# Order of the deferred spatial-gating and transpose work in the step queue that runs beneath the key and query projections

A Trainium2 kernel in Tile, reviewed for correctness before it was run.

## The reference

~~~python
import math
import jax, jax.numpy as jnp
from jax import lax
import numpy as np
D_MODEL = 2048
BATCH = 1
SEQ = 256
DEPTH = 1
MEM_LEN = 256
EPS = 1e-6
SG_CHUNK = 128
SG_GROUPS = 8
SG_WIDTH = D_MODEL // 2
SG_GROUP_DIM = SG_WIDTH // SG_GROUPS
GLA_HEADS = 4
GLA_DK = D_MODEL // 2
GLA_DV = D_MODEL
GLA_HEAD_K = GLA_DK // GLA_HEADS
GLA_HEAD_V = GLA_DV // GLA_HEADS
GLA_GATE_RANK = 16
GLA_TAU = 16.0
GLA_CHUNK = 64
GLA_LOG_DECAY_MIN = -1.0
XA_HEADS = 4
XA_HEAD_DIM = 128
XA_WIDTH = XA_HEADS * XA_HEAD_DIM
D_FF = 5632
CONV_WIDTH = 3
IN_SPLITS = (2 * SG_WIDTH, GLA_DK, GLA_DK, GLA_DV, GLA_DV, GLA_GATE_RANK, D_MODEL, D_MODEL)
N_IN = 2 * SG_WIDTH + 2 * GLA_DK + 2 * GLA_DV + GLA_GATE_RANK + 2 * D_MODEL
kernel_name = 'hybrid_sgmlp_gla_xattn_convffn_block'
def rmsnorm(x, g):
    xf = x.astype(jnp.float32)
    y = xf * lax.rsqrt(jnp.mean(xf * xf, axis=-1, keepdims=True) + EPS)
    return (y * g.astype(jnp.float32)).astype(x.dtype)
def layernorm(x, g, b):
    xf = x.astype(jnp.float32)
    mu = jnp.mean(xf, axis=-1, keepdims=True)
    xc = xf - mu
    y = xc * lax.rsqrt(jnp.mean(xc * xc, axis=-1, keepdims=True) + EPS)
    return (y * g.astype(jnp.float32) + b.astype(jnp.float32)).astype(x.dtype)
def spatial_gating(u, v, w_s, b_s):
    B, S, _ = v.shape
    n = S // SG_CHUNK
    vc = v.reshape(B, n, SG_CHUNK, SG_GROUPS, SG_GROUP_DIM)
    causal = jnp.tril(jnp.ones((SG_CHUNK, SG_CHUNK), dtype=bool))
    w = jnp.where(causal[None], w_s, 0).astype(v.dtype)
    s = jnp.einsum('gts,bnsge->bntge', w, vc) + b_s.T.astype(v.dtype)[None, None, :, :, None]
    return u * s.reshape(B, S, SG_WIDTH)
def gla_chunked(q, k, v, log_a):
    B, S, H, dk = q.shape
    dv = v.shape[-1]
    n = S // GLA_CHUNK
    def to_chunks(t):
        return t.astype(jnp.float32).reshape(B, n, GLA_CHUNK, H, t.shape[-1]).transpose(1, 0, 3, 2, 4)
    qc = to_chunks(q) * (dk ** -0.5)
    kc = to_chunks(k)
    vc = to_chunks(v)
    bcum = jnp.cumsum(to_chunks(log_a), axis=3)
    b_last = bcum[:, :, :, -1:, :]
    q_in = qc * jnp.exp(bcum)
    k_in = kc * jnp.exp(-bcum)
    k_st = kc * jnp.exp(b_last - bcum)
    causal = jnp.tril(jnp.ones((GLA_CHUNK, GLA_CHUNK), dtype=bool))
    attn = jnp.where(causal, jnp.einsum('nbhcd,nbhsd->nbhcs', q_in, k_in), 0.0)
    o_intra = jnp.einsum('nbhcs,nbhse->nbhce', attn, vc)
    def step(state, xs):
        q_c, k_c, v_c, dec = xs
        o = jnp.einsum('bhcd,bhde->bhce', q_c, state)
        state = state * dec[:, :, 0, :, None] + jnp.einsum('bhcd,bhce->bhde', k_c, v_c)
        return state, o
    init = jnp.zeros((B, H, dk, dv), jnp.float32)
    _, o_inter = lax.scan(step, init, (q_in, k_st, vc, jnp.exp(b_last)))
    o = o_intra + o_inter
    return o.transpose(1, 0, 3, 2, 4).reshape(B, S, H, dv).astype(v.dtype)
def token_mixer(h, w_in, sg_ln_g, sg_ln_b, sg_w, sg_b, gla_w_gate2, gla_b_gate, gla_norm_g,
                w_proj_a, w_proj_b, w_out):
    B, S, _ = h.shape
    idx = [int(i) for i in np.cumsum(IN_SPLITS)[:-1]]
    z = h @ w_in
    z_sg, q, k, v, og, g_lr, m_a, m_b = jnp.split(z, idx, axis=-1)
    z_sg = jax.nn.gelu(z_sg, approximate=False)
    u, vs = jnp.split(z_sg, 2, axis=-1)
    y_a = spatial_gating(u, layernorm(vs, sg_ln_g, sg_ln_b), sg_w, sg_b)
    gate_logit = (g_lr @ gla_w_gate2 + gla_b_gate).astype(jnp.float32)
    log_a = jnp.maximum(jax.nn.log_sigmoid(gate_logit) / GLA_TAU, GLA_LOG_DECAY_MIN)
    o = gla_chunked(q.reshape(B, S, GLA_HEADS, GLA_HEAD_K), k.reshape(B, S, GLA_HEADS, GLA_HEAD_K),
                    v.reshape(B, S, GLA_HEADS, GLA_HEAD_V), log_a.reshape(B, S, GLA_HEADS, GLA_HEAD_K))
    o = rmsnorm(o, gla_norm_g) * jax.nn.silu(og.reshape(B, S, GLA_HEADS, GLA_HEAD_V))
    y_b = o.reshape(B, S, GLA_DV)
    merged = jax.nn.sigmoid(m_a) * (y_a @ w_proj_a) + jax.nn.sigmoid(m_b) * (y_b @ w_proj_b)
    return merged @ w_out
def memory_cross_attention(h, mem_n, wq, wk, wv, wo):
    B, S, _ = h.shape
    M = mem_n.shape[1]
    q = (h @ wq).reshape(B, S, XA_HEADS, XA_HEAD_DIM)
    k = (mem_n @ wk).reshape(B, M, XA_HEADS, XA_HEAD_DIM)
    v = (mem_n @ wv).reshape(B, M, XA_HEADS, XA_HEAD_DIM)
    s = jnp.einsum('bshd,bmhd->bhsm', q, k).astype(jnp.float32) * (XA_HEAD_DIM ** -0.5)
    p = jax.nn.softmax(s, axis=-1).astype(v.dtype)
    o = jnp.einsum('bhsm,bmhd->bshd', p, v).reshape(B, S, XA_WIDTH)
    return o @ wo
def conv_ffn(h, w_up, conv_w, conv_b, w_down):
    hid = h @ w_up
    rhs = conv_w[:, None, :].astype(hid.dtype)
    hid = lax.conv_general_dilated(hid, rhs, window_strides=(1,), padding=[(CONV_WIDTH - 1, 0)],
                                   dimension_numbers=('NWC', 'WIO', 'NWC'),
                                   feature_group_count=2 * D_FF) + conv_b.astype(hid.dtype)
    gate, up = jnp.split(hid, 2, axis=-1)
    return (jax.nn.gelu(gate, approximate=True) * up) @ w_down
def setup_inputs(seed: int = 0) -> dict:
    key = jax.random.key(seed)
    ks = jax.random.split(key, 32)
    f32 = jnp.float32
    def nrm(k, shape, scale):
        return jax.random.normal(k, shape, f32) * scale
    def gain(k, shape):
        return 1.0 + 0.1 * jax.random.normal(k, shape, f32)
    L, D = DEPTH, D_MODEL
    return {
        'x': nrm(ks[0], (BATCH, SEQ, D), 1.0),
        'mem': nrm(ks[1], (BATCH, MEM_LEN, D), 1.0),
        'pre_norm_mix': gain(ks[2], (L, D)),
        'w_in': nrm(ks[3], (L, D, N_IN), D ** -0.5),
        'sg_ln_g': gain(ks[4], (L, SG_WIDTH)),
        'sg_ln_b': nrm(ks[5], (L, SG_WIDTH), 0.02),
        'sg_w': nrm(ks[6], (L, SG_GROUPS, SG_CHUNK, SG_CHUNK), SG_CHUNK ** -0.5),
        'sg_b': gain(ks[7], (L, SG_GROUPS, SG_CHUNK)),
        'gla_w_gate2': nrm(ks[8], (L, GLA_GATE_RANK, GLA_DK), GLA_GATE_RANK ** -0.5),
        'gla_b_gate': nrm(ks[9], (L, GLA_DK), 0.1),
        'gla_norm_g': gain(ks[10], (L, GLA_HEAD_V)),
        'w_proj_a': nrm(ks[11], (L, SG_WIDTH, D), SG_WIDTH ** -0.5),
        'w_proj_b': nrm(ks[12], (L, GLA_DV, D), GLA_DV ** -0.5),
        'w_out': nrm(ks[13], (L, D, D), D ** -0.5),
        'post_norm_mix': gain(ks[14], (L, D)),
        'pre_norm_xa': gain(ks[15], (L, D)),
        'mem_norm_g': gain(ks[16], (L, D)),
        'xa_wq': nrm(ks[17], (L, D, XA_WIDTH), D ** -0.5),
        'xa_wk': nrm(ks[18], (L, D, XA_WIDTH), D ** -0.5),
        'xa_wv': nrm(ks[19], (L, D, XA_WIDTH), D ** -0.5),
        'xa_wo': nrm(ks[20], (L, XA_WIDTH, D), XA_WIDTH ** -0.5),
        'post_norm_xa': gain(ks[21], (L, D)),
        'pre_norm_ffn': gain(ks[22], (L, D)),
        'ffn_w_up': nrm(ks[23], (L, D, 2 * D_FF), D ** -0.5),
        'ffn_conv_w': nrm(ks[24], (L, CONV_WIDTH, 2 * D_FF), CONV_WIDTH ** -0.5),
        'ffn_conv_b': nrm(ks[25], (L, 2 * D_FF), 0.02),
        'ffn_w_down': nrm(ks[26], (L, D_FF, D), D_FF ** -0.5),
        'post_norm_ffn': gain(ks[27], (L, D)),
    }
def reference(x, mem, pre_norm_mix, w_in, sg_ln_g, sg_ln_b, sg_w, sg_b, gla_w_gate2, gla_b_gate,
              gla_norm_g, w_proj_a, w_proj_b, w_out, post_norm_mix, pre_norm_xa, mem_norm_g,
              xa_wq, xa_wk, xa_wv, xa_wo, post_norm_xa, pre_norm_ffn, ffn_w_up, ffn_conv_w,
              ffn_conv_b, ffn_w_down, post_norm_ffn):
    for l in range(DEPTH):
        h = rmsnorm(x, pre_norm_mix[l])
        y = token_mixer(h, w_in[l], sg_ln_g[l], sg_ln_b[l], sg_w[l], sg_b[l], gla_w_gate2[l],
                        gla_b_gate[l], gla_norm_g[l], w_proj_a[l], w_proj_b[l], w_out[l])
        x = x + rmsnorm(y, post_norm_mix[l])
        h = rmsnorm(x, pre_norm_xa[l])
        m = rmsnorm(mem, mem_norm_g[l])
        y = memory_cross_attention(h, m, xa_wq[l], xa_wk[l], xa_wv[l], xa_wo[l])
        x = x + rmsnorm(y, post_norm_xa[l])
        h = rmsnorm(x, pre_norm_ffn[l])
        y = conv_ffn(h, ffn_w_up[l], ffn_conv_w[l], ffn_conv_b[l], ffn_w_down[l])
        x = x + rmsnorm(y, post_norm_ffn[l])
    return x
_drawn_inputs = setup_inputs
def setup_inputs(seed=0):
    import zlib
    import numpy as np
    out = dict(_drawn_inputs(seed))
    spreads = {}
    factors = {'sg_ln_b': 7.495, 'gla_b_gate': 2.765, 'ffn_conv_b': 4.082}
    for name, (base, spread) in spreads.items():
        noise = np.random.default_rng([zlib.crc32(name.encode()), seed]).standard_normal(out[name].shape)
        drawn = base * np.exp(spread * noise) if base else spread * noise
        out[name] = __import__('jax').numpy.asarray(drawn.astype(out[name].dtype))
    for name, factor in factors.items():
        out[name] = (out[name] * factor).astype(out[name].dtype)
    return out
~~~

## The kernel before

This version deadlocked:

~~~text
DeadlockException: Deadlock detected!
Tile ya_1_0_1146 (needed by I-1147, InstTensorScalarPtr from kernel.py::396) is waiting for a slot of tag 'ya' of pool 'sg' (bufs=2); all of that tag's slots are held by ya_0_0_1078, ya_0_1_1108.
Tile yat_0_0_1209 (needed by I-1210, InstMatmult from kernel.py::181) is waiting for a slot of tag 'aux' of pool 'psum' (bufs=2); all of that tag's slots are held by sps_1_0_1141, sps_1_1_1171.
Tile KT_2_1518 (needed by I-1578, InstTensorTensor from kernel.py::440) is waiting for a slot of tag 'KT' of pool 'qkp' (bufs=2); all of that tag's slots are held by KT_0_1049, KT_1_1311.
Tile QT_2_1517 (needed by I-1626, InstTensorTensor from kernel.py::440) is waiting for a slot of tag 'QT' of pool 'qkp' (bufs=2); all of that tag's slots are held by QT_0_1048, QT_1_1310.
Tile tq_1671 (needed by I-1672, InstActivation from kernel.py::436) is waiting for a slot of tag 'tq' (without tag= or offset=, a tile's tag is its name) of pool 'qkp' (bufs=2); all of that tag's slots are held by tq_1575, tq_1623.
Tile v_0_0_1954 (needed by I-1962, InstMatmult from kernel.py::87) is waiting for a slot of tag 'mm' of pool 'psum' (bufs=6); all of that tag's slots are held by k_5_1628, k_6_1726, k_7_1835, q_5_1676, q_6_1787, q_7_1883.
[cut]
~~~

~~~python
import math
from contextlib import ExitStack
from functools import partial
import numpy as np
import concourse.bass as bass
import concourse.tile as tile
from concourse import mybir
from concourse._compat import with_exitstack
F32 = mybir.dt.float32
F32R = mybir.dt.float32r
AF = mybir.ActivationFunctionType
ALU = mybir.AluOpType
AX = mybir.AxisListType
P = 128
S = 256
NT = S // P
D = 2048
KD = D // P
SGW = 1024
SGG = 8
H = 4
DK = 1024
DV = 2048
HV = DV // H
XW = 512
FF = 5632
KF = FF // P
NJ = 2 * KF
EPS = 1e-6
UW = 2048
HW = 1024
C_MIX, C_XA, C_MEM, C_FFN = 0, KD, 2 * KD, 3 * KD
C_CB = 4 * KD
C_CW = C_CB + NJ
C_SGB = C_CW + 3 * NJ
N_COLS = C_SGB + SGG
K_ID, K_M0, K_M1 = 0, P, 3 * P
N_CONST = 5 * P
@with_exitstack
def block_kernel(ctx: ExitStack, tc: tile.TileContext, a, out):
    nc = tc.nc
    def pool(stack, name, bufs=1, space=None, side=None):
        kw = {"space": space} if space is not None else {}
        if side is not None:
            kw["side"] = side
        return stack.enter_context(tc.tile_pool(name=name, bufs=bufs, **kw))
    const = pool(ctx, "const")
    wpool = pool(ctx, "wpool")
    psum = pool(ctx, "psum", 1, bass.MemoryType.PSUM)
    stat = pool(ctx, "stat", 4)
    cols = const.tile([P, N_COLS], F32, name="cols")
    kst = const.tile([P, N_CONST], F32, name="kst")
    neg_half = const.tile([P, 2], F32, name="neg_half")
    ones = const.tile([P, P], F32, name="ones")
    nc.gpsimd.memset(neg_half, -0.5)
    nc.gpsimd.memset(ones, 1.0)
    ident = kst[:, K_ID:K_ID + P]
    def mm_psum(name):
        return psum.tile([P, 512], F32, tag="mm", bufs=6, name=name)
    def aux_psum(name):
        return psum.tile([P, 512], F32, tag="aux", bufs=2, name=name)
    later = []
    def step():
        if later:
            later.pop(0)()
    def flush():
        while later:
            step()
    def split_half(raw, p=None, bufs=4):
        p = wpool if p is None else p
        hi = p.tile([P, HW], F32R, tag="hi", bufs=bufs, name="hi")
        lo = p.tile([P, HW], F32R, tag="lo", bufs=bufs, name="lo")
        nc.scalar.copy(out=hi, in_=raw)
        nc.vector.tensor_tensor(out=lo, in0=raw, in1=hi.bitcast(F32), op=ALU.subtract)
        return hi, lo
    def load_raw(src):
        raw = wpool.tile([P, UW], F32, tag="raw", bufs=3, name="raw")
        nc.sync.dma_start(out=raw, in_=src)
        return [raw[:, i * HW:(i + 1) * HW] for i in range(UW // HW)]
    def pieces(w, n, nu):
        for u in range(nu):
            for half in load_raw(w[n, u]):
                yield split_half(half)
    def tok_mm(ps, xT, k, t, wh, wl, first, last):
        xh = xT[:, k, 0, t * P:(t + 1) * P]
        xl = xT[:, k, 1, t * P:(t + 1) * P]
        nc.tensor.matmul(ps, xh, wh, start=first, stop=False)
        nc.tensor.matmul(ps, xl, wh, start=False, stop=False)
        nc.tensor.matmul(ps, xh, wl, start=False, stop=last)
    def tok_block(w, n, xT, K, name, srcs=None):
        ps = [mm_psum(f"{name}_{n}_{t}") for t in range(NT)]
        kp = HW // 512
        for i, (hi, lo) in enumerate(srcs if srcs is not None else pieces(w, n, K * 512 // UW)):
            for kk in range(kp):
                k = i * kp + kk
                c = slice(kk * 512, (kk + 1) * 512)
                for t in range(NT):
                    tok_mm(ps[t], xT, k, t, hi[:, c], lo[:, c], k == 0, k == K - 1)
            if i > 0:
                step()
        return ps
    def feat_piece(ps, xT, i, hi, lo):
        kp = HW // P
        for kk in range(kp):
            k = i * kp + kk
            c = slice(kk * P, (kk + 1) * P)
            big = (ps, hi[:, c], xT[:, k, :, :])
            small = (ps[:, S:2 * S], lo[:, c], xT[:, k, 0, :])
            if k < KD - 1:
                nc.tensor.matmul(*big, start=k == 0, stop=False)
                nc.tensor.matmul(*small, start=False, stop=False)
            else:
                nc.tensor.matmul(*small, start=False, stop=False)
                nc.tensor.matmul(*big, start=False, stop=True)
    def feat_block(w, j, xT, name):
        ps = mm_psum(f"{name}_{j}")
        for i, (hi, lo) in enumerate(pieces(w, j, KD * P // UW)):
            feat_piece(ps, xT, i, hi, lo)
            step()
        return ps
    def feat_pair(w, js, xT, name, gains):
        pss = [mm_psum(f"{name}_{j}") for j in js]
        raws = [load_raw(w[j, 0]) for j in js]
        for _ in range(4):
            next(gains)
        for i in range(UW // HW):
            for ps, raw in zip(pss, raws):
                feat_piece(ps, xT, i, *split_half(raw[i]))
                next(gains, None)
                next(gains, None)
        return pss
    def rstd_of(ss, scale, name, out_=None):
        ms = stat.tile([P, 1], F32, tag="ms", name=f"ms_{name}")
        nc.vector.tensor_scalar(out=ms, in0=ss, scalar1=scale, scalar2=EPS, op0=ALU.mult, op1=ALU.add)
        r = stat.tile([P, 1], F32, tag="rs", name=f"rs_{name}") if out_ is None else out_
        nc.gpsimd.tensor_tensor(out=r, in0=ms, in1=neg_half[:, 0:1], op=ALU.pow)
        return r
    def row_rstd(xs, p, name, junk_of=None):
        rs = []
        for t in range(NT):
            ss4 = stat.tile([P, 4], F32, tag="ss4", name=f"ss4_{name}_{t}")
            for n in range(4):
                junk = junk_of(t, n) if junk_of else p.tile([P, 512], F32, tag="junk", bufs=2, name=f"jk_{name}")
                src = xs(t, n) if callable(xs) else xs[t][:, n * 512:(n + 1) * 512]
                nc.scalar.activation(out=junk, in_=src, func=AF.Square, accum_out=ss4[:, n:n + 1])
            ss = stat.tile([P, 1], F32, tag="ss", name=f"ss_{name}_{t}")
            nc.vector.reduce_sum(out=ss, in_=ss4, axis=AX.X)
            r = const.tile([P, 1], F32, name=f"r_{name}_{t}")
            rs.append(rstd_of(ss, 1.0 / D, f"{name}_{t}", r))
        return rs
    def row_bcast(rs, dst, name):
        tp = aux_psum(f"rb_{name}")
        for t in range(NT):
            dg = stat.tile([P, P], F32, tag="dg", bufs=2, name=f"dg_{name}_{t}")
            nc.vector.tensor_scalar_mul(dg, ident, rs[t])
            nc.tensor.matmul(tp[:, t * P:(t + 1) * P], ones, dg, start=True, stop=True)
        nc.scalar.copy(out=dst, in_=tp[:, 0:S])
    def split_psum(dst_hi, dst_lo, src, scale=None):
        if scale is None:
            nc.scalar.copy(out=dst_hi, in_=src)
            nc.vector.tensor_tensor(out=dst_lo, in0=src, in1=dst_hi.bitcast(F32), op=ALU.subtract)
        else:
            nc.scalar.activation(out=dst_hi, in_=src, func=AF.Copy, scale=scale)
            nc.vector.scalar_tensor_tensor(
                out=dst_lo, in0=src, scalar=scale, in1=dst_hi.bitcast(F32), op0=ALU.mult, op1=ALU.subtract)
    def gain_steps(xs, c0, dst, name):
        for k2 in range(KD // 2):
            tp = mm_psum(f"ntp_{name}_{k2}")
            for kk in range(2):
                for t in range(NT):
                    k = 2 * k2 + kk
                    nc.tensor.transpose(tp[:, (kk * NT + t) * P:(kk * NT + t + 1) * P], xs(t, k), ident)
            for kk in range(2):
                k = 2 * k2 + kk
                split_psum(dst[:, k, 0, :], dst[:, k, 1, :], tp[:, kk * S:(kk + 1) * S],
                           scale=cols[:, c0 + k:c0 + k + 1])
            yield
    def transp_split(src, t, dst, k0, name):
        tp = aux_psum(name)
        for i in range(4):
            nc.tensor.transpose(tp[:, i * P:(i + 1) * P], src[:, i * P:(i + 1) * P], ident)
        tv = tp.rearrange("p (k c) -> p k c", k=4)
        split_psum(dst[:, k0:k0 + 4, 0, t * P:(t + 1) * P], dst[:, k0:k0 + 4, 1, t * P:(t + 1) * P], tv)
    def load_tok(src, p, tag, name, bufs=2):
        ts = []
        for t in range(NT):
            x = p.tile([P, D], F32, tag=tag, bufs=bufs, name=f"{name}_{t}")
            nc.sync.dma_start(out=x, in_=src[t * P:(t + 1) * P, :])
            ts.append(x)
        return ts
    def bcast(p, src, n, tag, name):
        b = p.tile([P, n], F32, tag=tag, name=name)
        nc.sync.dma_start(out=b, in_=src.partition_broadcast(P))
        return b
    def post_norm(w, xT, K, xs, gbc, ygs, p, name, tail, wp=None, done=None, hook=None):
        nu = K * 512 // UW
        kp = HW // 512
        ss4 = [stat.tile([P, 4], F32, tag="ss4", name=f"ss4_{name}_{t}") for t in range(NT)]
        part = {}
        def leave(ps, n, t):
            sl = slice(n * 512, (n + 1) * 512)
            def square():
                junk = p.tile([P, 512], F32, tag="junk", bufs=2, name=f"jk_{name}")
                nc.scalar.activation(out=junk, in_=ps, func=AF.Square, accum_out=ss4[t][:, n:n + 1])
            def gain():
                nc.vector.tensor_tensor(out=ygs[t][:, sl], in0=ps, in1=gbc[:, sl], op=ALU.mult)
            for f in (square, gain) if t == 0 or n in tail else (gain, square):
                f()
            if n == 2:
                part[t] = stat.tile([P, 1], F32, tag="ss", name=f"ssy_{name}_{t}")
                nc.vector.reduce_sum(out=part[t], in_=ss4[t][:, 0:3], axis=AX.X)
                nc.vector.tensor_scalar(out=part[t], in0=part[t], scalar1=1.0 / D, scalar2=EPS, op0=ALU.mult, op1=ALU.add)
        def finish(t):
            ms = stat.tile([P, 1], F32, tag="ms", name=f"msy_{name}_{t}")
            nc.vector.tensor_scalar(out=ms, in0=ss4[t][:, 3:4], scalar1=1.0 / D, scalar2=part[t],
                                    op0=ALU.mult, op1=ALU.add)
            r = stat.tile([P, 1], F32, tag="rs", name=f"rsy_{name}_{t}")
            nc.gpsimd.tensor_tensor(out=r, in0=ms, in1=neg_half[:, 0:1], op=ALU.pow)
            for n in range(4):
                sl = slice(n * 512, (n + 1) * 512)
                nc.vector.scalar_tensor_tensor(
                    out=ygs[t][:, sl], in0=ygs[t][:, sl], scalar=r, in1=xs[t][:, sl], op0=ALU.mult, op1=ALU.add)
                if done is not None:
                    done(t, sl)
        head = [n for n in range(4) if n not in tail]
        for n in head:
            ps = tok_block(w, n, xT, K, name)
            for t in range(NT):
                leave(ps[t], n, t)
            if hook is not None and n == 0:
                hook()
        if not tail:
            for t in range(NT):
                finish(t)
            return
        pss = {(n, t): mm_psum(f"{name}_{n}_{t}") for n in tail for t in range(NT)}
        held = []
        for n, keep in tail.items():
            for i, half in enumerate(h for u in range(nu) for h in load_raw(w[n, u])):
                keeping = i >= nu * (UW // HW) - keep
                hi, lo = split_half(half, wp if keeping else None)
                ks = range(i * kp, (i + 1) * kp)
                if keeping:
                    held.append((n, ks, hi, lo))
                else:
                    for kk, k in enumerate(ks):
                        c = slice(kk * 512, (kk + 1) * 512)
                        for t in range(NT):
                            tok_mm(pss[n, t], xT, k, t, hi[:, c], lo[:, c], k == 0, k == K - 1)
        for t in range(NT):
            for n, ks, hi, lo in held:
                for kk, k in enumerate(ks):
                    c = slice(kk * 512, (kk + 1) * 512)
                    tok_mm(pss[n, t], xT, k, t, hi[:, c], lo[:, c], k == 0, k == K - 1)
                if k == K - 1:
                    leave(pss[n, t], n, t)
            finish(t)
    mt = ctx.enter_context(ExitStack())
    with ExitStack() as mix:
        mp = pool(mix, "mp", side="left")
        hT = mp.tile([P, KD, NT, S], F32R, name="hT")
        yaT = mp.tile([P, SGW // P, NT, S], F32R, name="yaT")
        gl = mix.enter_context(ExitStack())
        ep = pool(gl, "gexp", side="right")
        E1 = ep.tile([P, 8, 4, P], F32, name="E1")
        EK = ep.tile([P, 8, 2, P], F32, name="EK")
        rbc = ep.tile([P, S], F32, name="rbc")
        glr = ep.tile([33, S], F32, name="glr")
        gate2 = ep.tile([33, DK], F32, name="gate2")
        kr = ep.tile([P, 4, P], F32R, name="kr")
        sp = pool(gl, "sg", side="right")
        bst = [sp.tile([P, 2, 6], F32, tag="bst", bufs=2, name=f"bst_{t}") for t in range(NT)]
        vv = [sp.tile([P, SGW], F32, tag="vv", bufs=2, name=f"vv_{t}") for t in range(NT)]
        uu = [sp.tile([P, SGW], F32, tag="uu", bufs=2, name=f"uu_{t}") for t in range(NT)]
        sgw = sp.tile([P, SGG, P], F32, name="sgw")
        with ExitStack() as st2:
            xp0 = pool(st2, "sp0", side="right")
            xh = [[xp0.tile([P, 512], F32, name=f"x0_{t}_{i}") for i in range(4)] for t in range(NT)]
            first = [wpool.tile([P, UW], F32, tag="raw", bufs=3, name="raw") for _ in range(2)]
            def load_x(i):
                for t in range(NT):
                    nc.sync.dma_start(out=xh[t][i], in_=a["x"][t * P:(t + 1) * P, i * 512:(i + 1) * 512])
            def load_first(u, i):
                c = slice(i * HW, (i + 1) * HW)
                nc.sync.dma_start(out=first[u][:, c], in_=a["w_sg"][2, u, :, c])
            nc.sync.dma_start(out=ident, in_=a["kst"][:, K_ID:K_ID + P])
            load_first(0, 0)
            load_x(0)
            nc.sync.dma_start(out=cols, in_=a["cols"])
            load_first(0, 1)
            load_x(1)
            load_first(1, 0)
            load_x(2)
            load_first(1, 1)
            load_x(3)
            warm = aux_psum("warm")
            for _ in range(12):
                nc.tensor.matmul(warm[:, 0:P], ones, ones, start=True, stop=True)
            def halves():
                for r in first:
                    for i in range(2):
                        yield r[:, i * HW:(i + 1) * HW]
                for u in (2, 3):
                    yield from load_raw(a["w_sg"][2, u])
            gains = gain_steps(lambda t, k: xh[t][k // 4][:, k % 4 * P:(k % 4 + 1) * P], C_MIX, hT, "mix")
            def first_pieces():
                next(gains)
                for half in halves():
                    next(gains, None)
                    yield split_half(half)
            ps = tok_block(a["w_sg"], 2, hT, KD, "sg", first_pieces())
            rs = row_rstd(lambda t, n: xh[t][n], xp0, "mix")
            row_bcast(rs, rbc, "mix")
        nc.sync.dma_start(out=kst[:, P:], in_=a["kst"][:, P:])
        nc.sync.dma_start(out=gate2, in_=a["gate2"])
        nc.sync.dma_start(out=sgw, in_=a["sg_wT"])
        nc.gpsimd.affine_select(
            out=sgw, in_=sgw, pattern=[[0, SGG], [1, P]], compare_op=ALU.is_ge,
            fill=0.0, base=0, channel_multiplier=-1)
        lng = bcast(sp, a["sg_ln_g"], SGW, "lng", "lng")
        lnb = bcast(sp, a["sg_ln_b"], SGW, "lnb", "lnb")
        def sg_v(ps, n):
            for t in range(NT):
                sl = slice((n - 2) * 512, (n - 1) * 512)
                nc.scalar.activation(out=vv[t][:, sl], in_=ps[t], func=AF.Gelu, scale=rs[t])
                nc.vector.bn_stats(out=bst[t][:, n - 2, :], in_=vv[t][:, sl])
        def sg_u(ps, n):
            for t in range(NT):
                nc.scalar.activation(out=uu[t][:, n * 512:(n + 1) * 512], in_=ps[t], func=AF.Gelu, scale=rs[t])
        sg_v(ps, 2)
        sg_v(tok_block(a["w_sg"], 3, hT, KD, "sg"), 3)
        for t in range(NT):
            mv = stat.tile([P, 2], F32, tag="mv", name=f"mv_{t}")
            nc.vector.bn_aggr(out=mv, in_=bst[t])
            r = rstd_of(mv[:, 1:2], 1.0, f"ln_{t}")
            nc.vector.tensor_scalar(out=vv[t], in0=vv[t], scalar1=mv[:, 0:1], scalar2=r,
                                    op0=ALU.subtract, op1=ALU.mult)
            nc.vector.tensor_tensor(out=vv[t], in0=vv[t], in1=lng, op=ALU.mult)
            nc.vector.tensor_tensor(out=vv[t], in0=vv[t], in1=lnb, op=ALU.add)
        ps = feat_block(a["w_glr"], 0, hT, "glr")
        nc.scalar.copy(out=glr[0:32, :], in_=ps[0:32, S:2 * S])
        nc.vector.tensor_tensor(out=glr[0:32, :], in0=ps[0:32, 0:S], in1=glr[0:32, :], op=ALU.add)
        nc.vector.tensor_tensor(out=glr[0:32, :], in0=glr[0:32, :], in1=rbc[0:32, :], op=ALU.mult)
        nc.vector.memset(glr[32:33, :], 1.0)
        with ExitStack() as st2:
            lp = pool(st2, "lp", side="right")
            nc.scalar.copy(out=kr, in_=kst[:, K_M0:K_M0 + 4 * P].rearrange("p (a c) -> p a c", a=4))
            lh = lp.tile([P, NT * 2, 512], F32R, name="lh")
            ll = lp.tile([P, NT * 2, 512], F32R, name="ll")
            las, mns = [], []
            def gate(t, n):
                gps = aux_psum(f"gate_{t}_{n}")
                nc.tensor.matmul(gps, glr[:, t * P:(t + 1) * P], gate2[:, n * 512:(n + 1) * 512],
                                 start=True, stop=True)
                la = lp.tile([P, 512], F32, tag="la", bufs=4, name="la")
                mn = lp.tile([P, 512], F32, tag="mn", bufs=4, name="mn")
                nc.scalar.activation(out=la, in_=gps, func=AF.Abs)
                nc.vector.tensor_scalar_min(mn, gps, 0.0)
                las.append(la)
                mns.append(mn)
            def decay():
                for la in las:
                    nc.scalar.activation(out=la, in_=la, func=AF.Exp, scale=-1.0)
                for la in las:
                    nc.scalar.activation(out=la, in_=la, func=AF.Ln, bias=1.0)
                for i, (la, mn) in enumerate(zip(las, mns)):
                    nc.vector.tensor_tensor(out=la, in0=mn, in1=la, op=ALU.subtract)
                    nc.vector.tensor_scalar(out=la, in0=la, scalar1=1.0 / 16.0, scalar2=-1.0,
                                            op0=ALU.mult, op1=ALU.max)
                    nc.scalar.copy(out=lh[:, i, :], in_=la)
                    nc.vector.tensor_tensor(out=ll[:, i, :], in0=la, in1=lh[:, i, :].bitcast(F32), op=ALU.subtract)
            def cum(f):
                cps = aux_psum(f"cum_{f}")
                for t in range(NT):
                    i, c = t * 2 + f // 4, slice((f % 4) * P, (f % 4 + 1) * P)
                    for part in (lh, ll):
                        nc.tensor.matmul(cps[:, t * S:(t + 1) * S], part[:, i, c], kr[:, 2 * t:2 * t + 2, :],
                                         start=part is lh, stop=part is ll)
                nc.scalar.activation(out=E1[:, f, :, :], in_=cps.rearrange("p (a c) -> p a c", a=4), func=AF.Exp)
                nc.scalar.activation(out=EK[:, f, :, :],
                                     in_=cps.rearrange("p (a b c) -> p a b c", a=2, b=2)[:, :, 0, :],
                                     func=AF.Exp, scale=-1.0)
                for t in range(NT):
                    rb = rbc[:, t * P:(t + 1) * P]
                    for e in (E1[:, f, 2 * t, :], E1[:, f, 2 * t + 1, :], EK[:, f, t, :]):
                        nc.vector.tensor_tensor(out=e, in0=e, in1=rb, op=ALU.mult)
            def gating(n, t):
                sps = aux_psum(f"sps_{n}_{t}")
                for i in range(4):
                    g = n * 4 + i
                    nc.tensor.matmul(sps[:, i * P:(i + 1) * P], sgw[:, g, :], vv[t][:, g * P:(g + 1) * P],
                                     start=True, stop=True)
                ya = sp.tile([P, 512], F32, tag="ya", bufs=2, name=f"ya_{n}_{t}")
                for i in range(4):
                    g = n * 4 + i
                    nc.vector.scalar_tensor_tensor(
                        out=ya[:, i * P:(i + 1) * P], in0=sps[:, i * P:(i + 1) * P],
                        scalar=cols[:, C_SGB + g:C_SGB + g + 1], in1=uu[t][:, g * P:(g + 1) * P],
                        op0=ALU.add, op1=ALU.mult)
                later.append(lambda: transp_split(ya, t, yaT, 4 * n, f"yat_{n}_{t}"))
            later += [partial(gate, t, n) for t in range(NT) for n in range(2)] + [decay]
            sg_u(tok_block(a["w_sg"], 0, hT, KD, "sg"), 0)
            flush()
            later += [partial(cum, f) for f in range(8)]
            sg_u(tok_block(a["w_sg"], 1, hT, KD, "sg"), 1)
            flush()
        later += [partial(gating, n, t) for n in range(2) for t in range(NT)]
        ap_ = pool(mix, "atp", side="left")
        gnbc = bcast(ap_, a["gla_norm_g"], HV, "gnbc", "gnbc")
        ATs = []
        with ExitStack() as st:
            qp = pool(st, "qkp", side="right")
            def attend(h, KT, QT):
                aps = aux_psum(f"att_{h}")
                for i, c in enumerate((0, P, S)):
                    for kk in range(2):
                        nc.tensor.matmul(aps[:, i * P:(i + 1) * P], KT[:, kk, c:c + P], QT[:, kk, c:c + P],
                                         start=kk == 0, stop=kk == 1)
                AT = qp.tile([P, 3, P], F32, tag="AT", bufs=2, name=f"AT_{h}")
                nc.scalar.copy(out=AT, in_=aps[:, 0:3 * P].rearrange("p (a c) -> p a c", a=3))
                nc.gpsimd.affine_select(
                    out=AT[:, 0:2, :], in_=AT[:, 0:2, :], pattern=[[0, 2], [1, P]], compare_op=ALU.is_ge,
                    fill=0.0, base=0, channel_multiplier=-1)
                AS = ap_.tile([P, 2, 3, P], F32R, name=f"AS_{h}")
                split_psum(AS[:, 0, :, :], AS[:, 1, :, :], AT)
                ATs.append(AS)
            for h in range(H):
                QT = qp.tile([P, 2, S + P], F32, tag="QT", bufs=2, name=f"QT_{h}")
                KT = qp.tile([P, 2, S + P], F32, tag="KT", bufs=2, name=f"KT_{h}")
                for fi in range(2):
                    f = 2 * h + fi
                    for which, w, T in (("k", a["w_k"], KT), ("q", a["w_q"], QT)):
                        sc = 1.0 if which == "k" else 1.0 / 16.0
                        ps = feat_block(w, f, hT, which)
                        tq = qp.tile([P, S], F32, tag="tq", bufs=2, name="tq")
                        nc.scalar.activation(out=tq, in_=ps[:, S:2 * S], func=AF.Copy, scale=sc)
                        nc.vector.scalar_tensor_tensor(
                            out=tq, in0=ps[:, 0:S], scalar=sc, in1=tq, op0=ALU.mult, op1=ALU.add)
                        e = EK[:, f, :, :] if which == "k" else E1[:, f, 0:4:2, :]
                        nc.vector.tensor_tensor(
                            out=T[:, fi, 0:S].rearrange("p (a c) -> p a c", a=2),
                            in0=tq.rearrange("p (a c) -> p a c", a=2), in1=e, op=ALU.mult)
                        if which == "k":
                            nc.vector.tensor_tensor(out=T[:, fi, S:S + P], in0=tq[:, 0:P], in1=E1[:, f, 1, :], op=ALU.mult)
                        else:
                            nc.vector.tensor_tensor(out=T[:, fi, S:S + P], in0=tq[:, P:S], in1=E1[:, f, 3, :], op=ALU.mult)
                later.insert(0, partial(attend, h, KT, QT))
            flush()
        gl.close()
        bp = pool(mix, "ybp", side="left")
        ybT = bp.tile([P, KD, NT, S], F32R, name="ybT")
        with ExitStack() as st:
            gp = pool(st, "gla", side="right")
            for h in range(H):
                vps = tok_block(a["w_v"], h, hT, KD, "v")
                vs = []
                for t in range(NT):
                    v = gp.tile([P, 2, HV], F32R, tag="v", bufs=4, name=f"v_{h}_{t}")
                    split_psum(v[:, 0, :], v[:, 1, :], vps[t], scale=rs[t])
                    vs.append(v)
                ogps = tok_block(a["w_og"], h, hT, KD, "og")
                for t in range(NT):
                    g = gp.tile([P, HV], F32, tag="g", bufs=3, name=f"g_{h}_{t}")
                    nc.scalar.activation(out=g, in_=ogps[t], func=AF.Silu, scale=rs[t])
                    nc.vector.tensor_tensor(out=g, in0=g, in1=gnbc, op=ALU.mult)
                    ops = aux_psum(f"o_{h}_{t}")
                    terms = [(0, 0)] if t == 0 else [(2, 0), (1, 1)]
                    mms = [(ATs[h][:, ia, b, :], vs[sb][:, iv, :])
                           for b, sb in terms for ia, iv in ((0, 0), (1, 0), (0, 1))]
                    for i, (l, r) in enumerate(mms):
                        nc.tensor.matmul(ops, l, r, start=i == 0, stop=i == len(mms) - 1)
                    yb = gp.tile([P, HV], F32, tag="yb", bufs=3, name=f"yb_{h}_{t}")
                    ss = stat.tile([P, 1], F32, tag="ss", name=f"sso_{h}_{t}")
                    nc.scalar.activation(out=yb, in_=ops, func=AF.Square, accum_out=ss)
                    r = rstd_of(ss, 1.0 / HV, f"o_{h}_{t}")
                    nc.vector.scalar_tensor_tensor(out=yb, in0=ops, scalar=r, in1=g, op0=ALU.mult, op1=ALU.mult)
                    later.append(partial(transp_split, yb, t, ybT, 4 * h, f"ybt_{h}_{t}"))
            flush()
        mpool = pool(mt, "mtp", side="right")
        mT = mpool.tile([P, KD, NT, S], F32R, name="mT")
        with ExitStack() as st:
            sp = pool(st, "mg", side="right")
            for n in range(4):
                acc = [None] * NT
                for wm, wp, yT, K in ((a["w_ma"], a["w_pa"], yaT, SGW // P), (a["w_mb"], a["w_pb"], ybT, KD)):
                    ps = tok_block(wm, n, hT, KD, "m")
                    sgs = []
                    for t in range(NT):
                        sg = sp.tile([P, 512], F32, tag="sgm", bufs=3, name=f"sgm_{n}_{t}")
                        nc.scalar.activation(out=sg, in_=ps[t], func=AF.Sigmoid, scale=rs[t])
                        sgs.append(sg)
                    ps = tok_block(wp, n, yT, K, "p")
                    for t in range(NT):
                        pr = sp.tile([P, 512], F32, tag="pr", bufs=5, name=f"pr_{n}_{t}")
                        nc.vector.tensor_tensor(out=pr, in0=ps[t], in1=sgs[t], op=ALU.mult)
                        if acc[t] is None:
                            acc[t] = pr
                        else:
                            nc.vector.tensor_tensor(out=pr, in0=pr, in1=acc[t], op=ALU.add)
                            later.append(partial(transp_split, pr, t, mT, 4 * n, f"mt_{n}_{t}"))
            flush()
    x3p = pool(ctx, "x3p", side="left")
    x3 = [x3p.tile([P, D], F32, name=f"x3_{t}") for t in range(NT)]
    rb3 = x3p.tile([P, S], F32, name="rb3")
    fs = ctx.enter_context(ExitStack())
    ftp = pool(fs, "ftp", side="left")
    fT = ftp.tile([P, KD, NT, S], F32R, name="fT")
    def chunk(xs):
        return lambda t, k: xs[t][:, k * P:(k + 1) * P]
    with ExitStack() as xa:
        yp = pool(xa, "yp1", side="left")
        x2 = [yp.tile([P, D], F32, name=f"x2_{t}") for t in range(NT)]
        with ExitStack() as st:
            sp = pool(st, "sp1", side="right")
            ms = load_tok(a["mem"], sp, "xin", "mem")
            gbc = bcast(yp, a["post_norm_mix"], D, "gbc", "gbc_mix")
            xs = load_tok(a["x"], sp, "xr", "xr")
            mg = gain_steps(chunk(ms), C_MEM, fT, "mem")
            def norm_mem():
                rm = row_rstd(ms, yp, "mem")
                for t in range(NT):
                    nc.vector.tensor_scalar_mul(ms[t], ms[t], rm[t])
                later.extend([partial(next, mg, None)] * 8)
            post_norm(a["w_o"], mT, KD, xs, gbc, x2, yp, "mix", {}, hook=norm_mem)
            flush()
        mt.close()
        xp = pool(xa, "xa", side="right")
        kT = xp.tile([P, H, S], F32, name="kT")
        qT = xp.tile([P, H, S], F32, name="qT")
        vt = xp.tile([P, NT, XW], F32, name="vt")
        oT = xp.tile([P, H, NT, S], F32R, name="oT")
        hs = xa.enter_context(ExitStack())
        hp = pool(hs, "h2p", side="right")
        hT = hp.tile([P, KD, NT, S], F32R, name="h2T")
        def head_feat(w, j, xT, dst, name):
            ps = feat_block(w, j, xT, name)
            tq = xp.tile([P, S], F32, tag="tq", bufs=2, name="tqx")
            nc.scalar.copy(out=tq, in_=ps[:, S:2 * S])
            nc.vector.tensor_tensor(out=dst[:, j, :], in0=ps[:, 0:S], in1=tq, op=ALU.add)
        later += [lambda: None] * 2 + [partial(next, gain_steps(chunk(x2), C_XA, hT, "xa"), None)] * 8
        for j in range(H):
            head_feat(a["xa_wk"], j, fT, kT, "xk")
        flush()
        rx = row_rstd(x2, yp, "xa")
        for j in range(H):
            head_feat(a["xa_wq"], j, hT, qT, "xq")
        hs.close()
        pns = []
        for t in range(NT):
            rsc = stat.tile([P, 1], F32, tag="rsc", name="rsc")
            nc.vector.tensor_scalar_mul(rsc, rx[t], 128 ** -0.5)
            for h2 in range(2):
                sps = aux_psum(f"sc_{t}_{h2}")
                for i in range(2):
                    h = 2 * h2 + i
                    nc.tensor.matmul(sps[:, i * S:(i + 1) * S], qT[:, h, t * P:(t + 1) * P], kT[:, h, :],
                                     start=True, stop=True)
                sv = sps.rearrange("p (h m) -> p h m", h=2)
                mx = stat.tile([P, 2], F32, tag="mx", name="mx")
                nc.vector.reduce_max(out=mx, in_=sv, axis=AX.X)
                nc.vector.tensor_scalar(out=mx, in0=mx, scalar1=rsc, scalar2=-1.0, op0=ALU.mult, op1=ALU.mult)
                pn = xp.tile([P, 2, S], F32, tag="pn", bufs=4, name=f"pn_{t}_{h2}")
                sm = stat.tile([P, 2], F32, tag="sm", name="sm")
                for i in range(2):
                    nc.scalar.activation(out=pn[:, i, :], in_=sv[:, i, :], func=AF.Exp, scale=rsc,
                                         bias=mx[:, i:i + 1], accum_out=sm[:, i:i + 1])
                ri = stat.tile([P, 2], F32, tag="ri", name="ri")
                nc.vector.reciprocal(out=ri, in_=sm)
                for i in range(2):
                    nc.vector.tensor_scalar_mul(pn[:, i, :], pn[:, i, :], ri[:, i:i + 1])
                pns.append(pn)
        vps = tok_block(a["xa_wv"], 0, fT, KD, "xv")
        for t in range(NT):
            nc.scalar.copy(out=vt[:, t, :], in_=vps[t])
        for h in range(H):
            tp = aux_psum(f"ptp_{h}")
            for m in range(NT):
                for t in range(NT):
                    nc.tensor.transpose(tp[:, (m * NT + t) * P:(m * NT + t + 1) * P],
                                        pns[t * 2 + h // 2][:, h % 2, m * P:(m + 1) * P], ident)
            pT = xp.tile([P, NT, S], F32, tag="pT", bufs=2, name=f"pT_{h}")
            nc.vector.tensor_copy(out=pT, in_=tp.rearrange("p (m s) -> p m s", m=2))
            ops = aux_psum(f"xo_{h}")
            for m in range(NT):
                nc.tensor.matmul(ops[:, 0:S], vt[:, m, h * P:(h + 1) * P], pT[:, m, :], start=m == 0, stop=m == NT - 1)
            split_psum(oT[:, h, 0, :], oT[:, h, 1, :], ops[:, 0:S])
        gbc = bcast(yp, a["post_norm_xa"], D, "gbc", "gbc_xa")
        wo = pool(xa, "woh", side="right")
        post_norm(a["xa_wo"], oT, H, x2, gbc, x3, yp, "xa", {2: 2, 3: 2}, wo)
    with ExitStack() as ff:
        fp = pool(ff, "ff", side="right")
        act = fp.tile([P, KF, NT, S], F32R, name="act")
        with ExitStack() as up:
            tp_ = pool(up, "tp_", side="left")
            def conv(ps, j):
                hd = tp_.tile([P, S + 2], F32, tag="hd", bufs=3, name="hd")
                cv = tp_.tile([P, S], F32, tag="cv", bufs=4, name="cv")
                nc.gpsimd.memset(hd[:, 0:2], 0.0)
                nc.scalar.copy(out=hd[:, 2:], in_=ps[:, S:2 * S])
                nc.vector.tensor_tensor(out=hd[:, 2:], in0=ps[:, 0:S], in1=hd[:, 2:], op=ALU.add)
                nc.vector.tensor_tensor(out=hd[:, 2:], in0=hd[:, 2:], in1=rb3, op=ALU.mult)
                w0 = C_CW + 3 * j
                nc.scalar.activation(out=cv, in_=hd[:, 2:], func=AF.Identity,
                                     scale=cols[:, w0 + 2:w0 + 3], bias=cols[:, C_CB + j:C_CB + j + 1])
                nc.vector.scalar_tensor_tensor(out=cv, in0=hd[:, 1:S + 1], scalar=cols[:, w0 + 1:w0 + 2],
                                               in1=cv, op0=ALU.mult, op1=ALU.add)
                nc.vector.scalar_tensor_tensor(out=cv, in0=hd[:, 0:S], scalar=cols[:, w0:w0 + 1],
                                               in1=cv, op0=ALU.mult, op1=ALU.add)
                return cv
            def glu(i, cs):
                nc.scalar.activation(out=cs[0], in_=cs[0], func=AF.Gelu_apprx_tanh)
                nc.vector.tensor_tensor(out=cs[0], in0=cs[0], in1=cs[1], op=ALU.mult)
                split_psum(act[:, i, 0, :], act[:, i, 1, :], cs[0])
            pss = feat_pair(a["w_up"], (0, KF), fT, "up", gain_steps(chunk(x3), C_FFN, fT, "ffn"))
            row_bcast(row_rstd(x3, tp_, "ffn", lambda t, n: act[:, 4 + 4 * t + n, :, :].rearrange("p a c -> p (a c)")), rb3, "ffn")
            glu(0, [conv(pss[0], 0), conv(pss[1], KF)])
            for i in range(1, KF):
                glu(i, [conv(feat_block(a["w_up"], j, fT, "up"), j) for j in (i, KF + i)])
        fs.close()
        with ExitStack() as dn:
            yp = pool(dn, "yp2", side="left")
            gbc = bcast(yp, a["post_norm_ffn"], D, "gbc", "gbc_ffn")
            y = [yp.tile([P, D], F32, name=f"y_{t}") for t in range(NT)]
            def store(t, sl):
                nc.sync.dma_start(out=out[t * P:(t + 1) * P, sl], in_=y[t][:, sl])
            post_norm(a["w_dn"], act, KF, x3, gbc, y, yp, "ffn", {3: 4}, done=store)
def _tok_layout(w):
    K, N = w.shape
    ku = UW // 512
    return np.ascontiguousarray(
        w.reshape(K // (ku * P), ku, P, N // 512, 512).transpose(3, 0, 2, 1, 4)
    ).reshape(N // 512, K // (ku * P), P, UW)
def _feat_layout(w):
    K, N = w.shape
    ku = UW // P
    return np.ascontiguousarray(
        w.reshape(K // (ku * P), ku, P, N // P, P).transpose(3, 0, 2, 1, 4)
    ).reshape(N // P, K // (ku * P), P, UW)
def _constants():
    i = np.arange(P)
    s, t = i[:, None], i[None, :]
    mid = (((t >= 64) & (s >= 64) & (s <= t)).astype(np.float32)
           - ((t < 64) & (s > t) & (s < 64)).astype(np.float32))
    after = (s > t).astype(np.float32)
    upto = (s <= t).astype(np.float32)
    return np.concatenate([np.eye(P, dtype=np.float32), mid, after, mid, upto], axis=1)
def kernel(**inputs):
    import concourse.bacc as bacc
    from concourse.bass_utils import run_bass_kernel_spmd
    w = {k: np.asarray(v) for k, v in inputs.items()}
    w_in = w["w_in"][0]
    o = np.cumsum([0, 2 * SGW, DK, DK, DV, DV, 16, D, D])
    part = {n: w_in[:, o[i]:o[i + 1]] for i, n in enumerate(("sg", "q", "k", "v", "og", "glr", "ma", "mb"))}
    gate2 = np.zeros((33, DK), np.float32)
    gate2[:16] = w["gla_w_gate2"][0]
    gate2[32] = w["gla_b_gate"][0]
    glr = np.zeros((D, P), np.float32)
    glr[:, :16] = part["glr"]
    def col(v):
        return v.reshape(-1, P).T
    cols = np.concatenate(
        [col(w[n][0]) for n in ("pre_norm_mix", "pre_norm_xa", "mem_norm_g", "pre_norm_ffn")]
        + [col(w["ffn_conv_b"][0])]
        + [w["ffn_conv_w"][0].reshape(3, NJ, P).transpose(2, 1, 0).reshape(P, 3 * NJ)]
        + [w["sg_b"][0].T],
        axis=1,
    )
    arrays = {
        "x": w["x"].reshape(S, D),
        "mem": w["mem"].reshape(S, D),
        "cols": cols,
        "kst": _constants(),
        "gate2": gate2,
        "sg_wT": w["sg_w"][0].transpose(2, 0, 1),
        "sg_ln_g": w["sg_ln_g"][0],
        "sg_ln_b": w["sg_ln_b"][0],
        "gla_norm_g": w["gla_norm_g"][0],
        "post_norm_mix": w["post_norm_mix"][0],
        "post_norm_xa": w["post_norm_xa"][0],
        "post_norm_ffn": w["post_norm_ffn"][0],
        "w_glr": _feat_layout(glr),
        "w_q": _feat_layout(part["q"]),
        "w_k": _feat_layout(part["k"]),
        "xa_wq": _feat_layout(w["xa_wq"][0]),
        "xa_wk": _feat_layout(w["xa_wk"][0]),
        "w_up": _feat_layout(w["ffn_w_up"][0]),
        "w_v": _tok_layout(part["v"]),
        "w_og": _tok_layout(part["og"]),
        "w_sg": _tok_layout(part["sg"]),
        "w_ma": _tok_layout(part["ma"]),
        "w_mb": _tok_layout(part["mb"]),
        "w_pa": _tok_layout(w["w_proj_a"][0]),
        "w_pb": _tok_layout(w["w_proj_b"][0]),
        "w_o": _tok_layout(w["w_out"][0]),
        "xa_wv": _tok_layout(w["xa_wv"][0]),
        "xa_wo": _tok_layout(w["xa_wo"][0]),
        "w_dn": _tok_layout(w["ffn_w_down"][0]),
    }
    arrays = {k: np.ascontiguousarray(v) for k, v in arrays.items()}
    nc = bacc.Bacc("TRN2", target_bir_lowering=False, num_devices=1)
    aps = {
        n: nc.dram_tensor(f"in_{n}", v.shape, mybir.dt.from_np(v.dtype), kind="ExternalInput").ap()
        for n, v in arrays.items()
    }
    out = nc.dram_tensor("out_0", (S, D), F32, kind="ExternalOutput").ap()
    with tile.TileContext(nc) as tc:
        block_kernel(tc, aps, out)
    r = run_bass_kernel_spmd(nc, [{f"in_{n}": v for n, v in arrays.items()}], core_ids=[0])
    return np.asarray(r.results[0]["out_0"]).reshape(1, S, D)
~~~

## The change

The spatial-gating products and the split transposes of their results run as small deferred jobs between the weight pieces of the key and query projections. The new version places each transpose job one position behind the head of the queue instead of at its end, so that the pair of `ya` tiles from one column half is transposed before the next half is gated. The two slots of `ya` and the two auxiliary PSUM banks then serve all four gating jobs, without any more on-chip memory.

~~~diff
--- before.py
+++ after.py
@@ -396,9 +396,9 @@
                     nc.vector.scalar_tensor_tensor(
                         out=ya[:, i * P:(i + 1) * P], in0=sps[:, i * P:(i + 1) * P],
                         scalar=cols[:, C_SGB + g:C_SGB + g + 1], in1=uu[t][:, g * P:(g + 1) * P],
                         op0=ALU.add, op1=ALU.mult)
-                later.append(lambda: transp_split(ya, t, yaT, 4 * n, f"yat_{n}_{t}"))
+                later.insert(1, partial(transp_split, ya, t, yaT, 4 * n, f"yat_{n}_{t}"))
             later += [partial(gate, t, n) for t in range(NT) for n in range(2)] + [decay]
             sg_u(tok_block(a["w_sg"], 0, hT, KD, "sg"), 0)
             flush()
             later += [partial(cum, f) for f in range(8)]
~~~

## The check

The check is the build for the chip, then a run in the instruction-level simulator with its race detector on. The run must end, and the outputs must be finite and agree with the reference within bounds. The ways it can end:

A. it passes
B. a data race: two accesses to the same memory (SBUF, PSUM or DRAM) that nothing orders, a PSUM bank conflict among them
C. a semaphore race: a wait that different increments can meet, or an increment or clear that is not ordered with a wait and can change what the wait sees
D. deadlock or hang: instructions wait on each other for ever, whether the build finds the cycle, the simulator stops, or the run times out
E. NaN or inf turns up in an output or on the way
F. wrong values: finite, but they differ from the reference by more than the check allows
G. a read of memory that was never written or still holds another tile's data, or an access out of bounds
H. the build refuses the kernel: no space, an operand or instruction that the hardware rules do not allow, or a check of the builder such as low-precision accumulation
I. the chip stops the program with an error

## The review, before the run

**Queue order, the place that deserves the least trust.** `step()` runs `later.pop(0)()`, so the running job is already out of the list when `later.insert(1, ...)` executes. Write G for gating and T for transpose, and start from [G00, G01, G10, G11].
- G00 leaves [G01, T00, G10, G11].
- G01 leaves [T00, T01, G10, G11].
- T00 and T01 run.
- G10 leaves [G11, T10], and G11 leaves [T10, T11].

The order is G00 G01 T00 T01 G10 G11 T10 T11. Inserting at index 1 of a one-element list is an append, so T10 is not lost.

**Step count.** `feat_block` has KD*P/UW = 1 unit of two halves, hence 2 steps. One head has four blocks, hence 8 steps, exactly the eight jobs. The queue is empty when `later.insert(0, partial(attend, h, KT, QT))` first runs. Attend 0 then runs at the first step of h=1. `flush()` drains attend 3 before `gl.close()`.

**`ya`, bufs=2.** `ya_1_0` is first written in G10. `ya_0_0` is last read in T00, which is now earlier in program order. The same holds for `ya_1_1` and T01. Previously T00 stood behind G11, which closed the reported cycle through `aux`.

**`aux`, bufs=2.** The tiles come in the order sps_0_0, sps_0_1, yat_0_0, yat_0_1, sps_1_0, sps_1_1, yat_1_0, yat_1_1, att_0. Each job fills and reads its own tile, so every release precedes the second-next allocation.

**Other reported waits.** `KT_2` and `QT_2` need attend 0, which runs in h=1. `tq` and the `mm` tiles are consumed directly after each block. These waits followed from the blocked `aux` and `ya`. Since slots follow program order within a tag and every release precedes its reuse, the earliest unfinished instruction can always proceed.

**Later phases, slots.**
- `pr`, bufs=5: the eighth tile needs the third, already transposed in the next n's steps.
- `yb`, bufs=3: two tiles per head, drained by the next `v` block.
- `stat` `ss4`, bufs=4: two from `post_norm` plus two from `norm_mem`.
- Held tails: four `hi`/`lo` pairs in four slots, in `woh` for xa and in `wpool` for ffn.
- `mm`, bufs=6: the xa tail holds four.

**Closures.** `partial` binds `ya`, `t`, `n` by value. `gating` looks up `sp` late, but `sp` still names the "sg" pool until after these jobs.

**Data order.** `vv` and `uu` are complete before gating. `yaT` is first read in the merge phase, after the flush. In `first_pieces`, gain step i+1 has been issued before piece i, so `hT` is written before it is read.

**PSUM.** `feat_piece` starts with one 512-column `big` matmul over the whole bank, then accumulates. In `gating`, the four `start=True, stop=True` products use disjoint columns and accumulate nothing across products; clearing bits leaves data intact, as the Trainium skill's PSUM page says. The two groups in `cum` run one after the other.

**Space.** Pools are unchanged. The tightest phases are about 207 KB per partition: `lp`, and `act` with `ftp` and `tp_`. The Trainium skill's SBUF page gives about 208 KB usable on trn2. This fits narrowly and is the main remaining build risk.

**Numerics.** The mask keeps t >= s in `sgw` and `AT`. Deferred `rs`, `rbc`, `rx` and `rb3` each apply the row scale once. The log-sigmoid form, 1/16 query scale, decay constants and convolution tap order match the reference. The hi/lo split keeps near-fp32 products. No uninitialised read was found: `glr` row 32 is set by memset and `hd[:, 0:2]` is zeroed.

A 0.86, B 0.02, C 0.01, D 0.05, E 0.01, F 0.02, G 0.01, H 0.02, I 0.00

Forecast: A

## The result

The version passed the check.

## Why

The earlier run and this run differ in one statement, and the earlier one decides most of the question.

**The old cycle.** With `later.append(...)`, the eight steps of head 0 ran G00 G01 G10 G11 T00 T01 T10 T11 (G for gating, T for transpose).
- In code order, `ya_0_0` and `ya_0_1` are written first. `ya_1_0` follows, and T00 comes after G11. The report shows `ya_1_0` waiting while `ya_0_0` and `ya_0_1` hold both `ya` slots. Their last readers are T00 and T01.
- In code order, `sps_1_0` and `sps_1_1` precede `yat_0_0`. The report shows `yat_0_0` waiting while those two hold both `aux` slots.
- `sps_1_0` is released only after its gating reads it into `ya_1_0`.

So the `ya` wait needs T00, T00 needs an `aux` bank, and that bank needs the `ya` write.

**The new order.** `later.pop(0)()` removes a job before running it, so `later.insert(1, partial(transp_split, ya, t, yaT, 4 * n, ...))` acts on the remaining jobs. The order becomes G00 G01 T00 T01 G10 G11 T10 T11. `ya_1_0` now follows the last read of `ya_0_0` in code. On `aux`, counting two tiles back, `yat_0_0` follows `sps_0_0`, and `sps_1_0` follows `yat_0_0`. Each earlier tile is fully read before its successor in code. Returning to append is the slip known to break this.

**The other reported waits.** `KT_2` and `QT_2` stand behind `KT_0`/`KT_1` and `QT_0`/`QT_1`, and `attend` for head 0 releases the first of each. `later.insert(0, partial(attend, h, KT, QT))` puts that job at the first step of head 1, but its `att_0` bank comes after the blocked `yat` tiles on `aux`. The waits on `tq` and `mm` are further downstream: a `tq` is freed by the write into `KT` or `QT`, and a projection bank by the work on `tq`. None of those lines changed, so the pass supports reading them as consequences. The printed report is cut.

**Data reaching the right place.** `ya`, `t` and `n` are locals of each `gating` call. The old lambda already captured them separately, so `partial` is not what cured the fault. `transp_split` writes `dst[:, k0:k0 + 4, ..., t * P:(t + 1) * P]`, four disjoint regions of `yaT`. An index using `t` in place of `n` would have written two regions twice and left the other two unwritten.

**All transposes run before use.** Each `feat_block` takes KD * P / UW = 1 unit, hence two halves and two steps. Four blocks per head give eight steps for eight jobs. `flush()` after the head loop would catch leftovers, before `yaT` is read in the merge phase.

**PSUM inside one job.** The four products of `gating` each use `start=True, stop=True` on their own 128 columns. None accumulates onto another, so a later start spoils nothing. A product spread over two matmuls, interleaved with another group in that bank, would have been at risk.

**What is not settled.** Other insertion indices were not run, so it is not shown that 1 is the only good one. By reading, index 0 would also put each transpose before the next gating. The size of the numerical margin is not shown, nor whether the new order costs or gains time.

## On a chip

The pass leaves open whether the chip's own rounding, in the split F32R matmuls and in the activation functions, stays within the same bounds. The Trainium skill's ScalarE page says the activations are piecewise cubics, with `exp` measured up to 165 ULP off; how closely the simulator follows that is not shown, and no chip run is shown.

## The review in hindsight

The review was right. The deciding step was to note that "the running job is already out of the list" when the insertion executes, then to write out the queue after each insertion. From that list it counted both scarce tags, `ya` and `aux`, and matched the eight jobs against the eight steps of head 0.

It also named the old fault correctly: T00 stood behind G11 and the cycle closed through `aux`.

One real weakness is the sentence "the earliest unfinished instruction can always proceed". It rests on every release preceding its reuse for every tag, but only some tags were counted, such as `ya`, `aux`, `pr`, `yb` and `ss4`. The conclusion held, though the text proves less than it claims.

The space estimate of about 207 KB was given as the main remaining build risk. The build accepted the pools, which the change had not touched.

## What to carry to other kernels

When deferred jobs are taken from a queue, write out the order they really run in, including whether the running job is still in the list when it inserts another. Then check each tag: with two slots, see whether a tile's first write comes, in code order, after the last read of the tile two before it. Where it does not, check that this read can run without waiting on anything that the new tile holds up. Look hard at jobs that hold a slot of one tag while needing one of another, since two such tags closed the cycle here. Where a deadlock report lists many waits, find the smallest closed cycle first, because the rest may be its consequences.
